# A change to a kernel

A Trainium2 kernel in Tile for eight cores. Each change is traced through the code before it is run; then its result is given, and at the end why.

## The inputs

From the reference program:

~~~python
D_MODEL = 1024
BATCH = 1
SEQ = 256
DEPTH = 1
DEC_BATCH = 1
DEC_SEQ = 1024
PAST_LEN = 128
N_ATTN_HEADS = 8
N_KV_HEADS = 2
ATTN_HEAD_DIM = 64
WINDOW = 128
ATTN_BLOCK = 128
ROPE_THETA = 10000.0
N_GLA_HEADS = 4
GLA_KEY_DIM = 64
GLA_VALUE_DIM = 128
GLA_GATE_RANK = 16
GLA_GATE_NORMALIZER = 16.0
GLA_CHUNK = 64
D_FF = 2816
EPS = 1e-6
ATTN_Q = N_ATTN_HEADS * ATTN_HEAD_DIM
ATTN_KV = N_KV_HEADS * ATTN_HEAD_DIM
GLA_QK = N_GLA_HEADS * GLA_KEY_DIM
GLA_V = N_GLA_HEADS * GLA_VALUE_DIM
MIX_WIDTH = ATTN_Q + GLA_V
IN_SPLIT_OFFSETS = [ATTN_Q, ATTN_Q + ATTN_KV, ATTN_Q + 2 * ATTN_KV, ATTN_Q + 2 * ATTN_KV + GLA_QK, ATTN_Q + 2 * ATTN_KV + 2 * GLA_QK, ATTN_Q + 2 * ATTN_KV + 2 * GLA_QK + GLA_V, ATTN_Q + 2 * ATTN_KV + 2 * GLA_QK + 2 * GLA_V, ATTN_Q + 2 * ATTN_KV + 2 * GLA_QK + 2 * GLA_V + GLA_GATE_RANK]
IN_PROJ_WIDTH = ATTN_Q + 2 * ATTN_KV + 2 * GLA_QK + 2 * GLA_V + 2 * GLA_GATE_RANK
kernel_name = 'hymba_swa_gla_macaron_encoder'
def setup_float32(seed: int = 0) -> dict:
    key = jax.random.key(0)
    ks = jax.random.split(key, 24)
    f32 = jnp.float32
    def w(k, shape, fan_in):
        return jax.random.normal(k, shape, f32) * (fan_in ** -0.5)
    def gain(k, shape):
        return 1.0 + 0.01 * jax.random.normal(k, shape, f32)
    return {
        'x_prompt': jax.random.normal(ks[0], (BATCH, SEQ, D_MODEL), f32),
        'x_sample': jax.random.normal(ks[1], (DEC_BATCH, DEC_SEQ, D_MODEL), f32),
        'norm_ffn1': gain(ks[2], (DEPTH, D_MODEL)),
        'w_ffn1_gate': w(ks[3], (DEPTH, D_MODEL, D_FF), D_MODEL),
        'w_ffn1_up': w(ks[4], (DEPTH, D_MODEL, D_FF), D_MODEL),
        'w_ffn1_down': w(ks[5], (DEPTH, D_FF, D_MODEL), D_FF),
        'norm_mix': gain(ks[6], (DEPTH, D_MODEL)),
        'w_in': w(ks[7], (DEPTH, D_MODEL, IN_PROJ_WIDTH), D_MODEL),
        'attn_sink': 0.5 * jax.random.normal(ks[8], (DEPTH, N_ATTN_HEADS), f32),
        'w_gla_decay_fwd': w(ks[9], (DEPTH, GLA_GATE_RANK, GLA_QK), GLA_GATE_RANK),
        'b_gla_decay_fwd': 0.1 * jax.random.normal(ks[10], (DEPTH, GLA_QK), f32),
        'w_gla_decay_bwd': w(ks[11], (DEPTH, GLA_GATE_RANK, GLA_QK), GLA_GATE_RANK),
        'b_gla_decay_bwd': 0.1 * jax.random.normal(ks[12], (DEPTH, GLA_QK), f32),
        'gla_out_norm': gain(ks[13], (DEPTH, GLA_VALUE_DIM)),
        'w_out': w(ks[14], (DEPTH, MIX_WIDTH, D_MODEL), MIX_WIDTH),
        'norm_ffn2': gain(ks[15], (DEPTH, D_MODEL)),
        'w_ffn2_gate': w(ks[16], (DEPTH, D_MODEL, D_FF), D_MODEL),
        'w_ffn2_up': w(ks[17], (DEPTH, D_MODEL, D_FF), D_MODEL),
        'w_ffn2_down': w(ks[18], (DEPTH, D_FF, D_MODEL), D_FF),
        'norm_final': gain(ks[19], (D_MODEL,)),
    }
def setup_float32(seed=0):
    import zlib
    import numpy as np
    out = dict(_drawn_inputs(seed))
    spreads = {}
    factors = {'norm_ffn1': 8.0,
     'norm_mix': 6.739,
     'attn_sink': 8.0,
     'b_gla_decay_fwd': 4.622,
     'b_gla_decay_bwd': 4.784,
     'gla_out_norm': 8.0,
     'norm_ffn2': 8.0,
     'norm_final': 5.676}
    for name, (base, spread) in spreads.items():
        noise = np.random.default_rng([zlib.crc32(name.encode()), seed]).standard_normal(out[name].shape)
        drawn = base * np.exp(spread * noise) if base else spread * noise
        out[name] = __import__('jax').numpy.asarray(drawn.astype(out[name].dtype))
    for name, factor in factors.items():
        out[name] = (out[name] * factor).astype(out[name].dtype)
    return out
def setup_inputs():
    return {k: jnp.asarray(v).astype(jnp.bfloat16) for k, v in setup_float32(0).items()}
~~~

## The kernel

This version passes the check below. Parts that the changes do not touch are left out, as marked.

~~~python
from contextlib import ExitStack
import numpy as np
import ml_dtypes
from concourse import bass, mybir
from concourse.libnrt import (
    PhysicalAddress,
    get_dma_mask_from_physical,
    logical_to_physical_core_id,
)
BF = mybir.dt.bfloat16
F32 = mybir.dt.float32
I32 = mybir.dt.int32
AF = mybir.ActivationFunctionType
OP = mybir.AluOpType
PE = mybir.EngineType.PE
ACT = mybir.EngineType.Activation
SP = mybir.EngineType.SP
POOL = mybir.EngineType.Pool
NT = 320
ARMS = 128
EPS = 1e-6
SUBS = ((128, 192), (0, 128))
BLK = ((0, 128), (128, 128), (256, 64))
# ... lines 24 to 95 left out
NWARM = 24
def kernel(tc, ins, outs):
    nc = tc.nc
    V, S, G, T, D = nc.vector, nc.scalar, nc.gpsimd, nc.tensor, nc.sync
    tabs = {k: nc.inline_tensor(a, name="tab_" + k) for k, a in _tables().items()}
    pid = D.partition_id()
    par = pid % 2
    def arm_peer(arm, lg):
        pp = logical_to_physical_core_id(lg, arm.node_id_4, trn_type="TRN2")
        pa = PhysicalAddress.from_phys(pp)
        mask = get_dma_mask_from_physical(arm.pa.phys, pp)
        return dict(pid=pa.pnc, routing_id=pa.rid, dma_engine_mask=mask)
    def incs(arm, src, dst):
        a = logical_to_physical_core_id(src, arm.node_id_4, trn_type="TRN2")
        b = logical_to_physical_core_id(dst, arm.node_id_4, trn_type="TRN2")
        return bin(get_dma_mask_from_physical(a, b)).count("1")
    with ExitStack() as es:
        sb = es.enter_context(tc.sbuf_pool(name="sb", bufs=1))
# ... lines 114 to 116 left out
        def bank(name, dt=F32):
            return pb.tile([128, 512 if dt == F32 else 1024], dt, name=name, tag="b")
        def dbank(name):
            return pg.tile([128, 2, 512], F32, name=name, tag="gu")
# ... lines 121 to 123 left out
        def st(shape, dt, name, tag=None, til=None):
            a, b = ph[0], ph[0] if til is None else til
            size = int(np.prod(shape[1:])) * (4 if dt == F32 else 2)
            size = -(-size // 32) * 32
            if tag in tags:
                off = tags[tag]
            else:
                off = 0
                for o, e in sorted((o, e) for o, e, x, y in placed if x <= b and a <= y):
                    if off + size <= o:
                        break
                    off = max(off, e)
                if tag:
                    tags[tag] = off
            placed.append((off, off + size, a, b))
            return sb.tile(shape, dt, name=name, tag=name, offset=off)
        def wt(shape, dt, name, tag):
            return wk.tile(shape, dt, name=name, tag=tag)
        last_mm = [None]
        def keep(t, n):
            for i in range(n):
                T.matmul(t[:, 1, 320:512], lhsT=ones[:], rhs=xm[:, i % 8, 0:192], start=True, stop=True)
        def mm(out, lhsT, rhs, start, stop):
            last_mm[0] = T.matmul(out, lhsT=lhsT, rhs=rhs, start=start, stop=stop)
        def bc(ap, n):
            return ap.unsqueeze(1).to_broadcast([ap.shape[0], n, ap.shape[1]])
        r1 = st([128, 8, NT], BF, "r1", til=9)
        r2 = [st([128, 4, 192], BF, "r2_0", til=9), st([128, 4, 192], BF, "r2_1", til=9), st([128, 8, 128], BF, "r2_2", til=9)]
        r3 = [st([128, 4, 192], BF, f"r3_{i}", til=9) for i in range(2)]
        YP = ((0, 512), (512, 384), (896, 128))
        r3e = [st([128, w], BF, f"r3e_{i}", til=9) for i, (_, w) in enumerate(YP)]
        nk = st([128, 2, 128], BF, "nk", til=9)
        nv = st([128, 2, 64], BF, "nv", til=9)
        pk = st([128, 3, 64], BF, "pk", til=9)
        pv = st([128, 3, 64], BF, "pv", til=9)
        gr = st([128, 3, 512], BF, "gr", til=9)
        grd = st([128, 3, 4], F32, "grd", til=9)
        fb0 = [st([128, 4, 512], BF, f"fb0{i}", til=9) for i in range(2)]
        fb = [None, st([128, 4, 1024], BF, "fb1", til=9), st([128, 2, 1024], BF, "fb2", til=9)]
        G.memset(pv[:], 0.0)
        shared = [r1, nk, nv, pk, pv, gr, grd, *r2, *r3, *r3e, *fb0, *fb[1:]]
        cc = es.enter_context(
            tc.collective(replica_groups=[list(range(8))], shared_outs=[t[:] for t in shared], sems=24)
        )
        sems = list(cc.sems)
        def pair_send(dst, src):
            sem = sems.pop()
            for arm in tc.SwitchCoreId([POOL], n=128):
                peer = dict(
                    pid=arm.pa.pnc ^ 1,
                    routing_id=arm.pa.rid,
                    dma_engine_mask=get_dma_mask_from_physical(arm.pa.phys, arm.pa.phys ^ 1),
                )
                cc.remote_dma(dst, src, remote_sem=sem, **peer)
            return lambda: cc.wait_inc(sem, 16, acquire=[dst])
        es.enter_context(tc.manual_schedule(engines={PE, ACT, SP, POOL}))
        xs = [st([128, 1024], BF, f"xs{b}") for b in range(2)]
# ... lines 181 to 186 left out
        def rows8(nm):
            return ins[nm][:].flatten().rearrange("(a b) -> a b", b=128)
        ones = st([128, 128], BF, "ones", til=9)
        V.memset(ones[:], 1.0)
# ... lines 191 to 196 left out
        FC = ((0, 2), (2, 4), (4, 6), (6, 8), (8, 10), (10, 11))
        def make_gu(i, til):
# ... lines 199 to 202 left out
            for c, (a, b) in enumerate(FC):
                for lst, nm in ((wg, "gate"), (wu, "up")):
                    src = ins[f"w_ffn{i}_{nm}"][0].rearrange("(k p) f -> p k f", p=128)
                    for kh in range(2 if i == 2 and b - a == 2 else 1):
                        ks = slice(4 * kh, 4 * kh + 4) if i == 2 and b - a == 2 else slice(0, 8)
                        loads.append((lst[c][:, ks, :], src[:, ks, a * 128 : b * 128]))
            def gate(k, f):
                c = [j for j, (a, b) in enumerate(FC) if a <= f < b][0]
                o = (f - FC[c][0]) * 128
                return wg[c][:, k, o : o + 128], wu[c][:, k, o : o + 128]
            return gate, loads
        def make_d(i, til):
            wd = [st([128, 1024], BF, f"w{i}d{k}", til=til) for k in range(11)]
            loads = [(wd[k][:], ins[f"w_ffn{i}_down"][0, k * 128 : k * 128 + 128, :]) for k in range(11)]
            return wd, loads
# ... lines 218 to 260 left out
        WK, WKS, WV, WGQ, WGK, WQ, WGG = 32, 160, 288, 608, 736, 864, 1120
# ... lines 262 to 264 left out
        G.tensor_copy(out=win[:, :, 96:160], in_=win[:, :, 32:96])
# ... lines 266 to 280 left out
        def pump(n):
            for o, i in late[:n]:
                d = D.dma_start(out=o, in_=i)
                tc.add_manual_dep(
                    d.ins,
                    last_mm[0].ins.name,
                    mybir.DependencyInfo(mybir.DependencyClass.Sync, mybir.DependencyReason.DATA),
                    reason="paced weight load",
                )
            del late[:n]
# ... lines 291 to 297 left out
        def warmup(n):
            for i in range(n):
                T.matmul(warm[:, i % 2, 0:128], lhsT=ones[:], rhs=ones[:], start=True, stop=True)
# ... lines 301 to 304 left out
        for src, o, n in ((xs[0], 0, 128), (xs[1], 128, 128), (xp, 256, 64)):
# ... lines 306 to 325 left out
        def rstat(ss, n, name, scale):
            ln = wt([128, NT], F32, "ln", "t1")
            S.activation(ln[:, 0:n], ss, AF.Ln, bias=eps[:], scale=scale)
            r = st([128, n], F32, name, til=ph[0] + (ph[0] == 3))
            S.activation(r[:], ln[:, 0:n], AF.Exp, scale=-0.5)
            return r
        ph[0] = 1
        h1 = st([128, 11, NT], BF, "h1", til=2)
        def gu1(gu, f, w):
            for k in range(8):
                mm(gu[:, w, 0:NT], gate1(k, f)[w], xg[:, k, :], k == 0, k == 7)
        def act1(gu, f):
            tmp = wt([128, 2, NT], BF, "gutmp", "t1")
            V.tensor_tensor(out=tmp[:], in0=gu[:, :, 0:NT], in1=bc(R1[:], 2), op=OP.mult)
            sl = wt([128, NT], BF, "slt", "t2")
            S.activation(sl[:], tmp[:, 0, :], AF.Silu)
            V.tensor_tensor(out=h1[:, f, :], in0=tmp[:, 1, :], in1=sl[:], op=OP.mult)
# ... lines 343 to 371 left out
        def down1(dn, m, ks):
            for k in ks:
                mm(dn[:, 0:NT], wd1[k][:, 128 * m : 128 * m + 128], h1[:, k, :], k == 0, k == 10)
                if m in (2, 4) and k == 4:
                    pump(2)
        def down1_out(dn, m):
            S.activation(s1[:, m, :], dn[:, 0:NT], AF.Copy, scale=0.5)
            V.scalar_tensor_tensor(
                out=x1[:, m, :], in0=dn[:, 0:NT], scalar=0.5, in1=xT[:, m, :], op0=OP.mult, op1=OP.add
            )
        def recv1(a, b):
            for m in range(a, b):
                V.tensor_tensor(out=x1[:, m, :], in0=x1[:, m, :], in1=r1[:, m, :], op=OP.add)
                if m not in XA:
                    V.tensor_scalar(out=xm[:, m, :], in0=x1[:, m, :], scalar1=gmix[:, m : m + 1], scalar2=None, op0=OP.mult)
        XA = ()
        def sq1(a, b):
            for m in range(a, b):
                if m in XA:
                    S.activation(xm[:, m, :], x1[:, m, :], AF.Copy, scale=gmix[:, m : m + 1])
                S.activation(xmq[:, m, :], x1[:, m, :], AF.Square)
        PIECES = ((0, 2), (2, 4), (4, 6), (6, 7), (7, 8))
# ... lines 394 to 396 left out
        for m in range(2):
            down1(dns[m], m, range(10, 11))
            down1_out(dns[m], m)
        waits = [pair_send(r1[:, 0:2, :], s1[:, 0:2, :])]
        for pi, (a, b) in enumerate(PIECES[1:], 1):
            for m in range(a, b):
                dn = bank("dn")
                down1(dn, m, range(11))
                down1_out(dn, m)
            waits.append(pair_send(r1[:, a:b, :], s1[:, a:b, :]))
            waits[pi - 1]()
            recv1(*PIECES[pi - 1])
            sq1(*PIECES[pi - 1])
        waits[4]()
        recv1(*PIECES[4])
        sq1(*PIECES[4])
        ph[0] = 3
        rT = st([128, NT], BF, "rT")
        G.memset(rT[:], 0.0)
        G.memset(rT[32:33, :], 1.0)
        va = st([128, 3, 64], BF, "va")
        gv = st([128, 3, 256], BF, "gv")
        G.memset(gv[64:128, 2, :], 0.0)
        amp = st([128, 4, 64], BF, "amp")
        G.memset(amp[64:128, :, :], 0.0)
        pr, ss = bank("pr"), bank("ss2")
        dk = dbank("dk")
        for k in range(8):
            mm(pr[:, 0:NT], win[:, k, 0:128], xm[:, k, :], k == 0, k == 7)
            for j, w in ((0, WK), (1, WKS)):
                mm(dk[:, j, 0:NT], win[:, k, w : w + 128], xm[:, k, :], k == 0, k == 7)
            mm(ss[:, 0:NT], ones[:], xmq[:, k, :], k == 0, k == 7)
        pump(2)
        R = rstat(ss[:, 0:NT], NT, "Rm", 1.0 / 1024)
        V.tensor_tensor(out=rT[0:32, :], in0=pr[0:32, 0:NT], in1=R[0:32, :], op=OP.mult)
        csR = st([128, 2, NT], BF, "csR")
        V.tensor_tensor(out=csR[:], in0=rope[:], in1=bc(R[:], 2), op=OP.mult)
        kt = wt([128, 2, NT], BF, "kt", "t1")
        V.tensor_tensor(out=kt[:], in0=dk[:, :, 0:NT], in1=csR[:], op=OP.mult)
        kr = st([128, NT], BF, "kr")
        V.tensor_tensor(out=kr[:], in0=kt[:, 0, :], in1=kt[:, 1, :], op=OP.add)
        def ring(name, sends, counts, acq):
            sem = sems.pop()
            for arm in tc.SwitchCoreId([POOL], n=ARMS):
                lg = arm.logical
                base, r = lg - lg % 8, lg % 8
                g, p = r // 2, r % 2
                for sh, dst, src in sends:
                    cc.remote_dma(dst, src, remote_sem=sem, **arm_peer(arm, base + 2 * ((g + sh) % 4) + p))
                tot = sum(n * incs(arm, base + 2 * ((g + j) % 4) + p, lg) for j, n in counts)
                cc.wait_inc(sem, tot, acquire=[a[:] for a in acq])
        ring(
            "k", [(1, nk[:, 0, :], kr[:, 128:256]), (3, nk[:, 1, :], kr[:, 0:128])]
            + [(3 - j, pk[:, j, :], kr[:, 256:320]) for j in range(3)], ((1, 2), (2, 1), (3, 2)), [nk, pk],
        )
        nm = st([128, 10], F32, "nm")
        den = st([128, 10], F32, "den")
        rden = st([128, 10], F32, "rden")
        oma = st([128, 2, NT], BF, "oma", til=4)
        omg = st([128, 2, NT], BF, "omg", til=4)
        def kpiece(b, j):
            i = b - 1 + j
            if i < 0:
                return nk[:, 0, :], nv[:, 0, :]
            if i > 1:
                return nk[:, 1, :], nv[:, 1, :]
            return kr[:, 128 * i : 128 * i + 128], va[:, i, :]
        JO = (0, 2, 1)
        def scores(b, hs):
            us_ = []
            for h in hs:
                e64 = slice(64 * (h % 2), 64 * (h % 2) + 64)
                sp = bank("sp")
                mm(sp[:, 0:256], ident, amask[:, 256 * b : 256 * b + 256], True, False)
                mm(sp[:, 384:385], ident, sinkb[:, h : h + 1], False, False)
                order = [1, 2, 0] if b == 0 else [0, 1, 2]
                for x, j in enumerate(order):
                    mm(
                        sp[:, 128 * JO[j] : 128 * JO[j] + 128], qr[e64, h // 2, 128 * b : 128 * b + 128], kpiece(b, j)[0][e64, :],
                        False, x == 2,
                    )
                us_.append((4 * b + h, sp))
            return us_
        def pscores():
            us_ = []
            for hp in range(2):
                sp = bank("sp")
                mm(sp[:, 64:256], ident, amask[:, 512:704], True, False)
                mm(sp[:, 256:257], ident, sinkb[:, 8 + hp : 9 + hp], False, False)
                for e in range(2):
                    e64 = slice(64 * e, 64 * e + 64)
                    for s in range(4):
                        rhs = kr[e64, 256:320] if s == 0 else pk[e64, s - 1, :]
                        mm(sp[e64, 64 * s : 64 * s + 64], qr[e64, hp, 256:320], rhs, False, s == 3)
                us_.append((8 + hp, sp))
            return us_
        def smax(units, w):
            for u, sp in units:
                V.tensor_reduce(out=nm[:, u : u + 1], in_=sp[:, 0 : w + 1], axis=mybir.AxisListType.X, op=OP.max, negate=True)
        def sexp(units, w):
            ps = []
            for u, sp in units:
                p_ = st([128, 386], BF, f"p_{u}", tag=f"p_{u % 4}{u // 8}")
                S.activation(p_[:, 0 : w + 1], sp[:, 0 : w + 1], AF.Exp, bias=nm[:, u : u + 1], accum_out=den[:, u : u + 1])
                ps.append((u, p_))
            return ps
        def snorm(ps, eng=V):
            u0, u1 = ps[0][0], ps[-1][0] + 1
            V.reciprocal(rden[:, u0:u1], den[:, u0:u1])
            out = []
            for u, p_ in ps:
                rd = st([128, 128], BF, f"rd_{u}", tag=f"rd_{u % 4}{u // 8}")
                eng.tensor_scalar(out=rd[:], in0=ident, scalar1=rden[:, u : u + 1], scalar2=None, op0=OP.mult)
                out.append((p_, rd))
            return out
        def probs(b, hs, ps):
            pts = []
            for h, (p_, rd) in zip(hs, ps):
                tp = bank("ptp")
                for j in range(3):
                    mm(tp[:, 128 * j : 128 * j + 128], p_[:, 128 * JO[j] : 128 * JO[j] + 128], rd[:], True, True)
                pt = st([128, 384], BF, f"pt{b}{h}", tag=f"pt{h}")
                if h % 2 != b:
                    S.copy(out=pt[:], in_=tp[:, 0:384])
                else:
                    V.tensor_copy(out=pt[:], in_=tp[:, 0:384])
                pts.append(pt)
            return pts
        def attend(b, pts):
            for h in range(4):
                e, hp = h % 2, h // 2
                for j in range(3):
                    mm(
                        oT[64 * e : 64 * e + 64, hp, 128 * b : 128 * b + 128], kpiece(b, j)[1],
                        pts[h][:, 128 * j : 128 * j + 128], j == 0, j == 2,
                    )
            (V.tensor_copy if b else S.copy)(out=oma[:, :, 128 * b : 128 * b + 128], in_=oT[:, :, 128 * b : 128 * b + 128])
        def pprobs(ps):
            pts = []
            for hp in range(2):
                p_, rd = ps[hp]
                tp = bank("ptp")
                for s in range(4):
                    mm(tp[0:64, 128 * s : 128 * s + 128], p_[:, 64 * s : 64 * s + 64], rd[:], True, True)
                pt = st([64, 512], BF, f"ptq{hp}")
                if hp == 0:
                    V.tensor_copy(out=pt[:], in_=tp[0:64, 0:512])
                else:
                    S.copy(out=pt[:], in_=tp[0:64, 0:512])
                pts.append(pt)
            return pts
        def pattend(pts):
            for hp in range(2):
                for e in range(2):
                    for s in range(4):
                        vv = va[0:64, 2, :] if s == 0 else pv[0:64, s - 1, :]
                        mm(
                            oT[64 * e : 64 * e + 64, hp, 256:320], vv, pts[hp][:, 128 * s + 64 * e : 128 * s + 64 * e + 64], s == 0, s == 3
                        )
            V.tensor_copy(out=oma[:, :, 256:320], in_=oT[:, :, 256:320])
        dq = dbank("dq")
        def qproj(j):
            for k in range(8):
                mm(dq[:, j, 0:NT], win[:, k, WQ + 128 * j : WQ + 128 * j + 128], xm[:, k, :], k == 0, k == 7)
        qproj(0)
        sn = bank("sn")
        for i, (o, n) in enumerate(BLK):
            for k in range(8):
                mm(sn[0:n, i : i + 1], xmq[:, k, o : o + n], ones[:, 0:1], k == 0, k == 7)
        z01, z2 = bank("z01"), bank("z2")
        for i, (o, n) in enumerate(BLK):
            dst = z01[:, 256 * i : 256 * i + 256] if i < 2 else z2[0:64, 0:256]
            mm(dst, rT[:, o : o + n], wdec[:], True, True)
        qproj(1)
        pump(2)
        la = st([128, 3, 256], BF, "la")
        zz = ((z01, 0, 128, 512), (z2, 2, 64, 256))
        abs_ = [st([128, w], F32, f"ab{i}") for zp, i, n, w in zz]
        for ab, (zp, i, n, w) in zip(abs_, zz):
            S.activation(ab[0:n, 0:w], zp[0:n, 0:w], AF.Abs)
        for ab, (zp, i, n, w) in zip(abs_, zz):
# ... lines 578 to 587 left out
        G.tensor_tensor(out=qc[:], in0=qraw[:], in1=bc(csR[:, 0, :], 2), op=OP.mult)
        rn = st([128, 3], F32, "rn")
        for c, n in ((slice(0, 2), 128), (slice(2, 3), 64)):
            S.activation(rn[0:n, c], sn[0:n, c], AF.Ln, bias=eps[0:n], scale=1.0 / 1024)
            S.activation(rn[0:n, c], rn[0:n, c], AF.Exp, scale=-0.5)
        dg = dbank("dg")
        for j, w in ((0, WGQ), (1, WGK)):
            for k in range(8):
                mm(dg[:, j, 0:NT], win[:, k, w : w + 128], xm[:, k, :], k == 0, k == 7)
        pump(3)
        gqk = st([128, 2, NT], BF, "gqk")
        V.tensor_tensor(out=gqk[:], in0=dg[:, :, 0:NT], in1=bc(R[:], 2), op=OP.mult)
        def vblock(i):
            o, n = BLK[i]
            dvi = bank("dvi")
            for k in range(8):
                mm(dvi[0:n, 0:320], xm[:, k, o : o + n], win[:, k, WV : WV + 320], k == 0, k == 7)
            return dvi
        def vout(i, dvi):
            n = BLK[i][1]
            S.activation(gv[0:n, i, :], dvi[0:n, 64:320], AF.Copy, scale=rn[0:n, i : i + 1])
            V.tensor_scalar(out=va[0:n, i, :], in0=dvi[0:n, 0:64], scalar1=rn[0:n, i : i + 1], scalar2=None, op0=OP.mult)
        vout(0, vblock(0))
        qp = dbank("qp")
        for j in range(2):
            mm(qp[:, j, 0:NT], cst[:, 128:256], qraw[:, j, :], True, True)
        pump(2)
        cb = dbank("cb")
        for i, (o, n) in enumerate(BLK):
            for d in range(2):
                tri = cst[:, 512 + 128 * d : 640 + 128 * d] if i < 2 else cst[0:64, 768 + 64 * d : 832 + 64 * d]
                ext = cst[:, 896:898] if i < 2 else cst[0:64, 898:900]
                lh = la[0:n, i, 128 * d : 128 * d + 128]
                mm(cb[:, d, o : o + n], lh, tri, True, True)
# ... lines 622 to 625 left out
        S.activation(e2[:], cb[:, :, 0:NT], AF.Exp, scale=-1.0)
        e1 = wt([128, 2, NT], BF, "e1", "t1")
        S.activation(e1[:], cb[:, :, 0:NT], AF.Exp, bias=ln8[:])
        dt_ = st([128, 2, 3], F32, "dt")
        scv = sc[:].rearrange("p d (a b) -> p d a b", b=2)
        V.tensor_tensor(out=dt_[:], in0=scv[:, :, :, 0], in1=scv[:, :, :, 1], op=OP.mult)
        gsd = st([128, 2, 2], F32, "gsd")
        V.tensor_tensor(out=gsd[:, :, 0:1], in0=dt_[:, :, 0:1], in1=dt_[:, :, 1:2], op=OP.mult)
        V.tensor_copy(out=gsd[:, :, 1:2], in_=dt_[:, :, 2:3])
        ke = st([128, 2, NT], BF, "ke")
        V.tensor_tensor(out=ke[:], in0=bc(gqk[:, 1, :], 2), in1=e2[:], op=OP.mult)
        dsc = st([128, 8, 128], BF, "dsc")
        scf = st([128, 2], F32, "scf")
# ... lines 639 to 641 left out
            for d in range(2):
                V.tensor_scalar(
                    out=dsc[:, 2 * i + d, :], in0=ident, scalar1=sc[:, d, 2 * i + 1 - d : 2 * i + 2 - d], scalar2=None, op0=OP.mult
                )
        for d in range(2):
            V.tensor_scalar(out=dsc[:, 6 + d, :], in0=ident, scalar1=scf[:, d : d + 1], scalar2=None, op0=OP.mult)
        ring("d", [(3 - j, grd[:, j, :], gsd[:].rearrange("p a b -> p (a b)")) for j in range(3)], ((1, 1), (2, 1), (3, 1)), [grd])
        qe = st([128, 2, NT], BF, "qe")
        V.tensor_tensor(out=qe[:], in0=bc(gqk[:, 0, :], 2), in1=e1[:], op=OP.mult)
        qs = wt([128, 2, NT], BF, "qs", "t1")
        V.tensor_tensor(out=qs[:], in0=qp[:, :, 0:NT], in1=bc(csR[:, 1, :], 2), op=OP.mult)
        qr = st([128, 2, NT], BF, "qr")
        V.tensor_tensor(out=qr[:], in0=qc[:], in1=qs[:], op=OP.add)
        vout(1, vblock(1))
        pump(3)
        vout(2, vblock(2))
        pump(3)
        ring(
            "v", [(1, nv[:, 0, :], va[:, 1, :]), (3, nv[:, 1, :], va[:, 0, :])]
            + [(3 - j, pv[0:64, j, :], va[0:64, 2, :]) for j in range(3)], ((1, 2), (2, 1), (3, 2)), [nv, pv],
        )
        kn = st([128, 8, 128], BF, "kn")
        ktp = [bank("ktpa"), bank("ktpb")]
        for c in range(8):
            i2, d = (c // 2, c % 2) if c < 6 else (c - 6, c - 6)
            pos = (0, 1, 2, 3, 6, 7, 4, 5)[c]
            o2, n2 = BLK[i2]
# ... lines 669 to 671 left out
        V.tensor_copy(out=kn[0:64, 6:8, :].rearrange("p a b -> p (a b)"), in_=ktp[1][0:64, 256:512])
        dgg = dbank("dgg")
        def ggproj(j):
            for k in range(8):
                mm(dgg[:, j, 0:NT], win[:, k, WGG + 128 * j : WGG + 128 * j + 128], xm[:, k, :], k == 0, k == 7)
        ggproj(0)
        C = st([128, 4, 3], F32, "C")
        grv = grd[:].rearrange("p j c -> p c j")
        for d in range(2):
            order = (2, 1, 0) if d == 0 else (0, 1, 2)
            q2 = slice(2 * d, 2 * d + 2)
            V.tensor_copy(out=C[:, q2, order[0]], in_=gm[:, 3 * d + order[0] : 3 * d + order[0] + 1].to_broadcast([128, 2]))
            V.tensor_scalar(
                out=C[:, q2, order[1]], in0=grv[:, q2, order[0]],
                scalar1=gm[:, 3 * d + order[1] : 3 * d + order[1] + 1], scalar2=None, op0=OP.mult,
            )
            V.scalar_tensor_tensor(
                out=C[:, q2, order[2]], in0=grv[:, q2, order[0]], scalar=gm[:, 3 * d + order[2] : 3 * d + order[2] + 1],
                in1=grv[:, q2, order[1]], op0=OP.mult, op1=OP.mult,
            )
        diag = st([128, 4, 3, 128], BF, "diag")
        for c in range(4):
            for j in range(3):
                (G if c % 2 else V).tensor_scalar(out=diag[:, c, j, :], in0=ident, scalar1=C[:, c, j : j + 1], scalar2=None, op0=OP.mult)
        kd = st([128, 2], F32, "kd")
        V.tensor_tensor(out=kd[:, 0:1], in0=sc[:, 0, 2:3], in1=dt_[:, 0, 0:1], op=OP.mult)
        V.tensor_tensor(out=kd[:, 1:2], in0=sc[:, 1, 1:2], in1=dt_[:, 1, 1:2], op=OP.mult)
        us, up = bank("us"), bank("up")
        def ustate(dst, parts):
            for h in range(2):
                for x, (c, i) in enumerate(parts):
                    n = BLK[i][1]
                    mm(
                        dst[64 * h : 64 * h + 64, :], kn[0:n, c, 64 * h : 64 * h + 64],
                        gv[0:n, i, 128 * h : 128 * h + 128], x == 0, x == len(parts) - 1,
                    )
        ustate(us[:, 0:128], ((4, 0), (2, 1)))
        ustate(us[:, 256:384], ((5, 1), (1, 0)))
        ustate(us[:, 128:256], ((6, 2),))
        ustate(us[:, 384:512], ((7, 2),))
        ustate(up[:, 0:128], ((0, 0),))
        ustate(up[:, 128:256], ((3, 1),))
        gs = st([128, 512], BF, "gs")
        S.copy(out=gs[:], in_=us[:])
        ring("g", [(3 - j, gr[:, j, :], gs[:]) for j in range(3)], ((1, 1), (2, 1), (3, 1)), [gr])
        Us = st([128, 2, 128], F32, "Us")
        S.activation(Us[:, 0, :], up[:, 0:128], AF.Copy, scale=sc[:, 0, 2:3])
        S.activation(Us[:, 1, :], up[:, 128:256], AF.Copy, scale=sc[:, 1, 1:2])
        ggproj(1)
        keep(dgg, 4)
        pump(3)
        ggr = st([128, 2, NT], BF, "ggr")
        V.tensor_tensor(out=ggr[:], in0=dgg[:, :, 0:NT], in1=bc(R[:], 2), op=OP.mult)
        sg = st([128, 2, NT], BF, "sg")
        gt = st([128, 2, NT], F32, "gt", tag="gt")
        gtb = st([128, 2, NT], BF, "gtb", tag="gtb")
        gmask = bc(cst[:, 1024:1280], 2)
# ... lines 729 to 738 left out
        def amask_mul(h):
            V.tensor_tensor(
                out=am[h][:].rearrange("p (a b) c -> p a (b c)", a=2),
                in0=aps[h][:].rearrange("p (a c) -> p a c", a=2), in1=gmask, op=OP.mult,
            )
# ... lines 744 to 747 left out
                mm(app[0:64, h, 64 * d : 64 * d + 64], ke[h64, d, 256:320], qe[h64, d, 256:320], True, True)
        sc1 = scores(1, (0, 1))
        for h in range(2):
            smax(sc1[h : h + 1], 384)
            amask_mul(h)
        e1a = sexp(sc1, 384)
        V.tensor_scalar(out=sg[:], in0=ggr[:], scalar1=-60.0, scalar2=None, op0=OP.max)
        S.activation(gt[:], sg[:], AF.Exp, scale=-1.0)
        sc1 = scores(1, (2, 3))
        smax(sc1, 384)
        e1a += sexp(sc1, 384)
        for d in range(2):
            V.tensor_tensor(
                out=amp[0:64].rearrange("p (h d) c -> p h d c", d=2)[:, :, d, :],
                in0=app[0:64, :, 64 * d : 64 * d + 64],
                in1=bc(cst[0:64, 1024 + 128 * d : 1088 + 128 * d], 2),
                op=OP.mult,
            )
        pump(3)
        ps1 = snorm(e1a, G)
        og = dbank("og")
        keep(og, 5)
        sin = [bank("sina"), bank("sinb")]
        for c in range(4):
            for j in range(3):
                dst = sin[c % 2][:, 128 * (c // 2) : 128 * (c // 2) + 128]
                mm(dst, diag[:, c, j, :], gr[:, j, 128 * c : 128 * c + 128], j == 0, j == 2)
        SS = {}
        for d in range(2):
            for i in range(3):
                SS[d, i] = st([128, 128], BF, f"SS{d}{i}")
                src = sin[i == 2][:, 128 * d : 128 * d + 128]
                sc_ = sc[:, d, 2 * i + d : 2 * i + d + 1]
                if i == 1 - d:
                    V.scalar_tensor_tensor(out=SS[d, i][:], in0=src, scalar=kd[:, d : d + 1], in1=Us[:, d, :], op0=OP.mult, op1=OP.add)
                elif i == 2:
                    S.activation(SS[d, i][:], src, AF.Copy, scale=sc_)
                else:
                    V.tensor_scalar(out=SS[d, i][:], in0=src, scalar1=sc_, scalar2=None, op0=OP.mult)
        S.activation(gt[:], gt[:], AF.Ln, bias=1.0)
        S.activation(gtb[:], gt[:], AF.Exp, scale=-1.0)
        psc = pscores()
        V.tensor_tensor(out=sg[:], in0=ggr[:], in1=gtb[:], op=OP.mult)
        smax(psc, 256)
        keep(og, 4)
        for h in range(2):
            h64 = slice(64 * h, 64 * h + 64)
            first = True
            for i in (2, 0, 1):
                o, n = BLK[i]
                for d in range(2):
                    rhs = am[h][:, 2 * i + d, :] if i < 2 else amp[:, 2 * h + d, :]
                    mm(og[:, h, o : o + n], gv[:, i, 128 * h : 128 * h + 128], rhs, first, False)
                    first = False
            for i, (o, n) in enumerate(BLK):
                for d in range(2):
                    mm(og[:, h, o : o + n], SS[d, i][h64, :], qe[h64, d, o : o + n], False, i == 2 and d == 1)
        pump(3)
        osq = st([128, 2, NT], BF, "osq")
        gt2 = st([128, 2, NT], BF, "gt2")
        oT = dbank("oT")
        epa = sexp(psc, 256)
        S.activation(osq[:], og[:, :, 0:NT], AF.Square)
        V.scalar_tensor_tensor(out=gt2[:], in0=og[:, :, 0:NT], scalar=ggla, in1=sg[:], op0=OP.mult, op1=OP.mult)
        pt1 = probs(1, (0, 1), ps1[0:2])
        keep(oT, 3)
        gln = st([128, 2, NT], BF, "gln", tag="gtb")
        glt = st([128, 2, NT], F32, "glt", tag="gt")
        for h in range(2):
            gss = bank("gss")
            mm(gss[:, 0:NT], ones[:], osq[:, h, :], True, True)
            S.activation(glt[:, h, :], gss[:, 0:NT], AF.Ln, bias=eps[:], scale=1.0 / 128)
        S.activation(gln[:], glt[:], AF.Exp, scale=-0.5)
        pt1 += probs(1, (2, 3), ps1[2:4])
        V.tensor_tensor(out=omg[:], in0=gt2[:], in1=gln[:], op=OP.mult)
        psp = snorm(epa, G)
        pump(3)
        keep(oT, 2)
        sc0 = scores(0, (0, 1))
        keep(oT, 3)
        smax(sc0, 384)
        attend(1, pt1)
        e0a = sexp(sc0, 384)
        ppt = pprobs(psp)
        sc0 = scores(0, (2, 3))
        smax(sc0, 384)
        pattend(ppt)
        pump(2)
        e0a += sexp(sc0, 384)
        ph[0] = 4
        wd2, ld2 = make_d(2, 9)
# ... lines 839 to 847 left out
        def oproj(si, bank_ap, ms):
            o, n = SUBS[si]
            for x, m in enumerate(ms):
                dst = bank_ap[:, x * n : x * n + n]
                for k in (2, 3, 0, 1):
                    mm(dst, wout[:, k, 128 * m : 128 * m + 128], omix[k][:, o : o + n], x == 0 and k == 2, k == 1 and x == len(ms) - 1)
            return ms, bank_ap[:, 0 : len(ms) * n].rearrange("p (m t) -> p m t", t=n)
        def oev(si, part):
            ms, ov = part
            sl_ = slice(ms[0], ms[-1] + 1)
            S.copy(out=s2[si][:, sl_, :], in_=ov)
        def oadd(si, part):
            ms, ov = part
            sl_ = slice(ms[0], ms[-1] + 1)
            V.tensor_tensor(out=x2[si][:, sl_, :], in0=ov, in1=x2[si][:, sl_, :], op=OP.add)
        def orecv(si, parts, r):
            base = parts[0][0][0]
            for ms, ov in parts:
                sl_ = slice(ms[0], ms[-1] + 1)
                V.tensor_tensor(out=x2[si][:, sl_, :], in0=x2[si][:, sl_, :], in1=r[:, ms[0] - base : ms[-1] + 1 - base, :], op=OP.add)
                for m in ms:
                    if m % 2 == 0:
                        V.tensor_scalar(out=xf[si][:, m, :], in0=x2[si][:, m, :], scalar1=gffn2[:, m : m + 1], scalar2=None, op0=OP.mult)
                    else:
                        S.activation(xf[si][:, m, :], x2[si][:, m, :], AF.Copy, scale=gffn2[:, m : m + 1])
        ps0 = snorm(e0a)
        da = dbank("opa")
        pa_ = [oproj(0, da[:, 0, :], (0, 1)), oproj(0, da[:, 1, :], (2, 3))]
        for p_ in pa_:
            oev(0, p_)
        wa = pair_send(r2[0][:], s2[0][:, 0:4, :])
        pt0 = probs(0, (0, 1, 2, 3), ps0)
        pump(3)
        pb_ = [oproj(0, bank("op_"), (4, 5)), oproj(0, bank("op_"), (6, 7))]
        for p_ in pb_:
            oev(0, p_)
        wb = pair_send(r2[1][:], s2[0][:, 4:8, :])
        attend(0, pt0)
        for p_ in pa_:
            oadd(0, p_)
        wa()
        orecv(0, pa_, r2[0])
        for p_ in pb_:
            oadd(0, p_)
        pc_ = [oproj(1, bank("op_"), (0, 1, 2, 3)), oproj(1, bank("op_"), (4, 5, 6, 7))]
        oev(1, pc_[0])
        wb()
        orecv(0, pb_, r2[1])
        oev(1, pc_[1])
        wc = pair_send(r2[2][:], s2[1][:])
        for p_ in pc_:
            oadd(1, p_)
# ... lines 900 to 902 left out
        def stat2(si):
            n = SUBS[si][1]
            for m0 in range(0, 8, 4):
                S.activation(xfq[si][:, m0 : m0 + 4, :], x2[si][:, m0 : m0 + 4, :], AF.Square)
            ss = bank("ss3")
            for k in range(8):
                mm(ss[:, 0:n], ones[:], xfq[si][:, k, :], k == 0, k == 7)
            R2[si] = rstat(ss[:, 0:n], n, f"R2_{si}", 1.0 / 1024)
        def gu2(si, f0, nf):
            n = SUBS[si][1]
            gu = dbank("gu2")
            for w in range(2):
                for f in range(f0, f0 + nf):
                    for k in range(8):
                        mm(gu[:, w, (f - f0) * n : (f - f0) * n + n], gate2(k, f)[w], xf[si][:, k, :], k == 0, k == 7)
            return gu
        def act2(si, f0, nf, gu):
            n = SUBS[si][1]
# ... lines 921 to 953 left out
        def yrecv(m0):
            waits[5 + m0 // 4]()
            V.tensor_tensor(out=y0[:, m0 : m0 + 4, :], in0=x2[0][:, m0 : m0 + 4, :], in1=r3[m0 // 4][:], op=OP.add)
            S.activation(y0q[:, m0 : m0 + 4, :], y0[:, m0 : m0 + 4, :], AF.Square)
        for m0 in range(0, 8, 4):
            for ma in (m0, m0 + 2):
# ... lines 960 to 968 left out
                if ma == 4:
                    yrecv(0)
            waits.append(pair_send(r3[m0 // 4][:], s3[0][:, m0 : m0 + 4, :]))
        g1 = gu2(1, 2, 3)
        yrecv(4)
# ... lines 974 to 979 left out
        OB = ((1, 0, 128), (2, 128, 64))
# ... lines 981 to 1003 left out
        def gather(parts, late_=False):
            js = [(sems.pop(), *p) for p in parts]
            for arm in tc.SwitchCoreId([POOL, SP], n=ARMS):
# ... lines 1007 to 1014 left out
                if r == 0:
                    for sem, buf, yo, n, sl, dsts in js:
                        cc.wait_inc(sem, sum(incs(arm, base + c, base) for c in range(8)), acquire=[buf[:]])
                        for dst, src in dsts:
                            D.dma_start(out=dst, in_=src)
# ... lines 1020 to 1042 left out
        for i, (c0, w) in enumerate(YP):
# ... lines 1044 to 1050 left out
            S.activation(s3[1][:, c0 : c0 + w], ye[:, 0:w], AF.Copy, scale=0.5)
            waits.append(pair_send(r3e[i][:], s3[1][:, c0 : c0 + w]))
        bsum = st([128, 1], F32, "bsum")
        for i, (c0, w) in enumerate(YP):
# ... lines 1055 to 1069 left out
~~~

## The check

Each version is built for the chip and then run in the instruction-level simulator with its race detector on. The run must end, and the outputs must be finite and agree with the reference within bounds. A version can fail by a data race, a semaphore race, a deadlock, NaN or inf, wrong values, a read of memory that it has not written, or a refusal by the build. The simulator fills memory that was never written with NaN and refuses most reads of bytes that still belong to an earlier tile. Tile gives a tile its slot at its first write; tiles of one tag take their slots in the order in which the code first writes them, while other ready work may be reordered; a deadlock over slots is found when the kernel is built. The race detector takes semaphore waits and drains, with what follows from them, as order. Queue order serves between TensorE's matmuls and transposes, except in the row-tile case below; on another engine it does not order a compute instruction's write after an earlier compute instruction's read, whatever the distance. It also counts as data races, when nothing orders them, two engines on one PSUM bank and 32-partition quadrant, reads included; two matmuls from different row tiles of one tiling mode into one bank and quadrant; and two Pool instructions in which different Q7 cores both read or both write the same 16 partitions, the cores being counted from each operand's start partition. A wait on an engine's compute instruction covers its earlier compute instructions. Most reads of SBUF or PSUM bytes last written under another tensor's name are refused, padding included.

## Change 1, to the kernel above

~~~diff
--- before.py
+++ after.py
@@ -152,16 +152,12 @@
         r3 = [st([128, 4, 192], BF, f"r3_{i}", til=9) for i in range(2)]
         YP = ((0, 512), (512, 384), (896, 128))
         r3e = [st([128, w], BF, f"r3e_{i}", til=9) for i, (_, w) in enumerate(YP)]
-        nk = st([128, 2, 128], BF, "nk", til=9)
-        nv = st([128, 2, 64], BF, "nv", til=9)
-        pk = st([128, 3, 64], BF, "pk", til=9)
-        pv = st([128, 3, 64], BF, "pv", til=9)
+        rk = st([128, 3, NT], BF, "rk", til=9)
+        rv = st([128, 3, 200], BF, "rv", til=9)
         gr = st([128, 3, 512], BF, "gr", til=9)
-        grd = st([128, 3, 4], F32, "grd", til=9)
         fb0 = [st([128, 4, 512], BF, f"fb0{i}", til=9) for i in range(2)]
         fb = [None, st([128, 4, 1024], BF, "fb1", til=9), st([128, 2, 1024], BF, "fb2", til=9)]
-        G.memset(pv[:], 0.0)
-        shared = [r1, nk, nv, pk, pv, gr, grd, *r2, *r3, *r3e, *fb0, *fb[1:]]
+        shared = [r1, rk, rv, gr, *r2, *r3, *r3e, *fb0, *fb[1:]]
         cc = es.enter_context(
             tc.collective(replica_groups=[list(range(8))], shared_outs=[t[:] for t in shared], sems=24)
         )
@@ -414,7 +410,9 @@
         rT = st([128, NT], BF, "rT")
         G.memset(rT[:], 0.0)
         G.memset(rT[32:33, :], 1.0)
-        va = st([128, 3, 64], BF, "va")
+        vx = st([128, 200], BF, "vx")
+        va = vx[:, 0:192].rearrange("p (a b) -> p a b", b=64)
+        G.memset(vx[64:128, 128:192], 0.0)
         gv = st([128, 3, 256], BF, "gv")
         G.memset(gv[64:128, 2, :], 0.0)
         amp = st([128, 4, 64], BF, "amp")
@@ -426,7 +424,6 @@
             for j, w in ((0, WK), (1, WKS)):
                 mm(dk[:, j, 0:NT], win[:, k, w : w + 128], xm[:, k, :], k == 0, k == 7)
             mm(ss[:, 0:NT], ones[:], xmq[:, k, :], k == 0, k == 7)
-        pump(2)
         R = rstat(ss[:, 0:NT], NT, "Rm", 1.0 / 1024)
         V.tensor_tensor(out=rT[0:32, :], in0=pr[0:32, 0:NT], in1=R[0:32, :], op=OP.mult)
         csR = st([128, 2, NT], BF, "csR")
@@ -435,20 +432,18 @@
         V.tensor_tensor(out=kt[:], in0=dk[:, :, 0:NT], in1=csR[:], op=OP.mult)
         kr = st([128, NT], BF, "kr")
         V.tensor_tensor(out=kr[:], in0=kt[:, 0, :], in1=kt[:, 1, :], op=OP.add)
-        def ring(name, sends, counts, acq):
+        def ring(dst, src):
             sem = sems.pop()
             for arm in tc.SwitchCoreId([POOL], n=ARMS):
                 lg = arm.logical
                 base, r = lg - lg % 8, lg % 8
                 g, p = r // 2, r % 2
-                for sh, dst, src in sends:
-                    cc.remote_dma(dst, src, remote_sem=sem, **arm_peer(arm, base + 2 * ((g + sh) % 4) + p))
-                tot = sum(n * incs(arm, base + 2 * ((g + j) % 4) + p, lg) for j, n in counts)
-                cc.wait_inc(sem, tot, acquire=[a[:] for a in acq])
-        ring(
-            "k", [(1, nk[:, 0, :], kr[:, 128:256]), (3, nk[:, 1, :], kr[:, 0:128])]
-            + [(3 - j, pk[:, j, :], kr[:, 256:320]) for j in range(3)], ((1, 2), (2, 1), (3, 2)), [nk, pk],
-        )
+                for j in range(3):
+                    cc.remote_dma(dst[:, j, :], src[:], remote_sem=sem, **arm_peer(arm, base + 2 * ((g + 3 - j) % 4) + p))
+                tot = sum(incs(arm, base + 2 * ((g + j) % 4) + p, lg) for j in (1, 2, 3))
+                cc.wait_inc(sem, tot, acquire=[dst[:]])
+        ring(rk, kr)
+        pump(1)
         nm = st([128, 10], F32, "nm")
         den = st([128, 10], F32, "den")
         rden = st([128, 10], F32, "rden")
@@ -457,9 +452,9 @@
         def kpiece(b, j):
             i = b - 1 + j
             if i < 0:
-                return nk[:, 0, :], nv[:, 0, :]
+                return rk[:, 2, 128:256], rv[:, 2, 64:128]
             if i > 1:
-                return nk[:, 1, :], nv[:, 1, :]
+                return rk[:, 0, 0:128], rv[:, 0, 0:64]
             return kr[:, 128 * i : 128 * i + 128], va[:, i, :]
         JO = (0, 2, 1)
         def scores(b, hs):
@@ -486,7 +481,7 @@
                 for e in range(2):
                     e64 = slice(64 * e, 64 * e + 64)
                     for s in range(4):
-                        rhs = kr[e64, 256:320] if s == 0 else pk[e64, s - 1, :]
+                        rhs = kr[e64, 256:320] if s == 0 else rk[e64, s - 1, 256:320]
                         mm(sp[e64, 64 * s : 64 * s + 64], qr[e64, hp, 256:320], rhs, False, s == 3)
                 us_.append((8 + hp, sp))
             return us_
@@ -549,7 +544,7 @@
             for hp in range(2):
                 for e in range(2):
                     for s in range(4):
-                        vv = va[0:64, 2, :] if s == 0 else pv[0:64, s - 1, :]
+                        vv = va[0:64, 2, :] if s == 0 else rv[0:64, s - 1, 128:192]
                         mm(
                             oT[64 * e : 64 * e + 64, hp, 256:320], vv, pts[hp][:, 128 * s + 64 * e : 128 * s + 64 * e + 64], s == 0, s == 3
                         )
@@ -559,6 +554,7 @@
             for k in range(8):
                 mm(dq[:, j, 0:NT], win[:, k, WQ + 128 * j : WQ + 128 * j + 128], xm[:, k, :], k == 0, k == 7)
         qproj(0)
+        pump(1)
         sn = bank("sn")
         for i, (o, n) in enumerate(BLK):
             for k in range(8):
@@ -568,7 +564,7 @@
             dst = z01[:, 256 * i : 256 * i + 256] if i < 2 else z2[0:64, 0:256]
             mm(dst, rT[:, o : o + n], wdec[:], True, True)
         qproj(1)
-        pump(2)
+        pump(1)
         la = st([128, 3, 256], BF, "la")
         zz = ((z01, 0, 128, 512), (z2, 2, 64, 256))
         abs_ = [st([128, w], F32, f"ab{i}") for zp, i, n, w in zz]
@@ -594,7 +590,7 @@
         for j, w in ((0, WGQ), (1, WGK)):
             for k in range(8):
                 mm(dg[:, j, 0:NT], win[:, k, w : w + 128], xm[:, k, :], k == 0, k == 7)
-        pump(3)
+            pump(1)
         gqk = st([128, 2, NT], BF, "gqk")
         V.tensor_tensor(out=gqk[:], in0=dg[:, :, 0:NT], in1=bc(R[:], 2), op=OP.mult)
         def vblock(i):
@@ -608,10 +604,10 @@
             S.activation(gv[0:n, i, :], dvi[0:n, 64:320], AF.Copy, scale=rn[0:n, i : i + 1])
             V.tensor_scalar(out=va[0:n, i, :], in0=dvi[0:n, 0:64], scalar1=rn[0:n, i : i + 1], scalar2=None, op0=OP.mult)
         vout(0, vblock(0))
+        pump(1)
         qp = dbank("qp")
         for j in range(2):
             mm(qp[:, j, 0:NT], cst[:, 128:256], qraw[:, j, :], True, True)
-        pump(2)
         cb = dbank("cb")
         for i, (o, n) in enumerate(BLK):
             for d in range(2):
@@ -629,7 +625,7 @@
         dt_ = st([128, 2, 3], F32, "dt")
         scv = sc[:].rearrange("p d (a b) -> p d a b", b=2)
         V.tensor_tensor(out=dt_[:], in0=scv[:, :, :, 0], in1=scv[:, :, :, 1], op=OP.mult)
-        gsd = st([128, 2, 2], F32, "gsd")
+        gsd = vx[:, 192:200].bitcast(F32).rearrange("p (a b) -> p a b", b=2)
         V.tensor_tensor(out=gsd[:, :, 0:1], in0=dt_[:, :, 0:1], in1=dt_[:, :, 1:2], op=OP.mult)
         V.tensor_copy(out=gsd[:, :, 1:2], in_=dt_[:, :, 2:3])
         ke = st([128, 2, NT], BF, "ke")
@@ -645,7 +641,6 @@
                 )
         for d in range(2):
             V.tensor_scalar(out=dsc[:, 6 + d, :], in0=ident, scalar1=scf[:, d : d + 1], scalar2=None, op0=OP.mult)
-        ring("d", [(3 - j, grd[:, j, :], gsd[:].rearrange("p a b -> p (a b)")) for j in range(3)], ((1, 1), (2, 1), (3, 1)), [grd])
         qe = st([128, 2, NT], BF, "qe")
         V.tensor_tensor(out=qe[:], in0=bc(gqk[:, 0, :], 2), in1=e1[:], op=OP.mult)
         qs = wt([128, 2, NT], BF, "qs", "t1")
@@ -653,13 +648,10 @@
         qr = st([128, 2, NT], BF, "qr")
         V.tensor_tensor(out=qr[:], in0=qc[:], in1=qs[:], op=OP.add)
         vout(1, vblock(1))
-        pump(3)
+        pump(2)
         vout(2, vblock(2))
-        pump(3)
-        ring(
-            "v", [(1, nv[:, 0, :], va[:, 1, :]), (3, nv[:, 1, :], va[:, 0, :])]
-            + [(3 - j, pv[0:64, j, :], va[0:64, 2, :]) for j in range(3)], ((1, 2), (2, 1), (3, 2)), [nv, pv],
-        )
+        pump(1)
+        ring(rv, vx)
         kn = st([128, 8, 128], BF, "kn")
         ktp = [bank("ktpa"), bank("ktpb")]
         for c in range(8):
@@ -675,8 +667,9 @@
             for k in range(8):
                 mm(dgg[:, j, 0:NT], win[:, k, WGG + 128 * j : WGG + 128 * j + 128], xm[:, k, :], k == 0, k == 7)
         ggproj(0)
+        pump(2)
         C = st([128, 4, 3], F32, "C")
-        grv = grd[:].rearrange("p j c -> p c j")
+        grv = rv[:, :, 192:200].bitcast(F32).rearrange("p j c -> p c j")
         for d in range(2):
             order = (2, 1, 0) if d == 0 else (0, 1, 2)
             q2 = slice(2 * d, 2 * d + 2)
@@ -713,13 +706,13 @@
         ustate(up[:, 128:256], ((3, 1),))
         gs = st([128, 512], BF, "gs")
         S.copy(out=gs[:], in_=us[:])
-        ring("g", [(3 - j, gr[:, j, :], gs[:]) for j in range(3)], ((1, 1), (2, 1), (3, 1)), [gr])
+        ring(gr, gs)
         Us = st([128, 2, 128], F32, "Us")
         S.activation(Us[:, 0, :], up[:, 0:128], AF.Copy, scale=sc[:, 0, 2:3])
         S.activation(Us[:, 1, :], up[:, 128:256], AF.Copy, scale=sc[:, 1, 1:2])
         ggproj(1)
         keep(dgg, 4)
-        pump(3)
+        pump(1)
         ggr = st([128, 2, NT], BF, "ggr")
         V.tensor_tensor(out=ggr[:], in0=dgg[:, :, 0:NT], in1=bc(R[:], 2), op=OP.mult)
         sg = st([128, 2, NT], BF, "sg")
@@ -751,11 +744,13 @@
             smax(sc1[h : h + 1], 384)
             amask_mul(h)
         e1a = sexp(sc1, 384)
+        pump(2)
         V.tensor_scalar(out=sg[:], in0=ggr[:], scalar1=-60.0, scalar2=None, op0=OP.max)
         S.activation(gt[:], sg[:], AF.Exp, scale=-1.0)
         sc1 = scores(1, (2, 3))
         smax(sc1, 384)
         e1a += sexp(sc1, 384)
+        pump(2)
         for d in range(2):
             V.tensor_tensor(
                 out=amp[0:64].rearrange("p (h d) c -> p h d c", d=2)[:, :, d, :],
@@ -763,7 +758,6 @@
                 in1=bc(cst[0:64, 1024 + 128 * d : 1088 + 128 * d], 2),
                 op=OP.mult,
             )
-        pump(3)
         ps1 = snorm(e1a, G)
         og = dbank("og")
         keep(og, 5)
@@ -787,6 +781,7 @@
         S.activation(gt[:], gt[:], AF.Ln, bias=1.0)
         S.activation(gtb[:], gt[:], AF.Exp, scale=-1.0)
         psc = pscores()
+        pump(2)
         V.tensor_tensor(out=sg[:], in0=ggr[:], in1=gtb[:], op=OP.mult)
         smax(psc, 256)
         keep(og, 4)
@@ -802,8 +797,8 @@
             for i, (o, n) in enumerate(BLK):
                 for d in range(2):
                     mm(og[:, h, o : o + n], SS[d, i][h64, :], qe[h64, d, o : o + n], False, i == 2 and d == 1)
-        pump(3)
         osq = st([128, 2, NT], BF, "osq")
+        pump(2)
         gt2 = st([128, 2, NT], BF, "gt2")
         oT = dbank("oT")
         epa = sexp(psc, 256)
@@ -819,9 +814,9 @@
             S.activation(glt[:, h, :], gss[:, 0:NT], AF.Ln, bias=eps[:], scale=1.0 / 128)
         S.activation(gln[:], glt[:], AF.Exp, scale=-0.5)
         pt1 += probs(1, (2, 3), ps1[2:4])
+        pump(2)
         V.tensor_tensor(out=omg[:], in0=gt2[:], in1=gln[:], op=OP.mult)
         psp = snorm(epa, G)
-        pump(3)
         keep(oT, 2)
         sc0 = scores(0, (0, 1))
         keep(oT, 3)
@@ -829,6 +824,7 @@
         attend(1, pt1)
         e0a = sexp(sc0, 384)
         ppt = pprobs(psp)
+        pump(2)
         sc0 = scores(0, (2, 3))
         smax(sc0, 384)
         pattend(ppt)
@@ -877,7 +873,6 @@
             oev(0, p_)
         wa = pair_send(r2[0][:], s2[0][:, 0:4, :])
         pt0 = probs(0, (0, 1, 2, 3), ps0)
-        pump(3)
         pb_ = [oproj(0, bank("op_"), (4, 5)), oproj(0, bank("op_"), (6, 7))]
         for p_ in pb_:
             oev(0, p_)
~~~

### Trace

**Step 1. The hunks in order.**
- `nk`, `nv`, `pk`, `pv`, `grd` become `rk` [128,3,320] and `rv` [128,3,200], both BF. The memset of `pv` goes, and `shared` follows.
- `va` becomes a view of `vx` [128,200]. A Pool memset of `vx[64:128, 128:192]` is added.
- `ring` takes `(dst, src)`, with three sends and one count per source. Ring "k" is `ring(rk, kr)`.
- `kpiece`, `pscores` and `pattend` read slices of `rk` and `rv`.
- `gsd` becomes an F32 bitcast of `vx[:, 192:200]`, and `grv` of `rv[:, :, 192:200]`.
- Ring "d" is removed. Ring "v" is `ring(rv, vx)` and ring "g" is `ring(gr, gs)`.
- Many `pump` calls move or change count, and the one after `pt0` goes.

**Step 2. Slots of the exchange.** Does each reader get the neighbour it got before? The send `dst[:, j, :]` goes to group `(g + 3 - j) % 4`, so slot j on receiver g comes from group g+1+j. For g=0: j=0 from 1, j=1 from 2, j=2 from 3. The old left key came by shift 1, thus from g-1, which is slot 2; the new read is `rk[:, 2, 128:256]`, the same `kr[:, 128:256]`. The old right key came by shift 3, from g+1, slot 0; the new read is `rk[:, 0, 0:128]`. For values, `rv[:, 2, 64:128]` is the left core's `va` block 1, and `rv[:, 0, 0:64]` the right core's block 0. The prompt pieces keep their j: `rk[e64, s - 1, 256:320]` and `rv[0:64, s - 1, 128:192]`. All match.

**Step 3. Semaphore totals.** A core now receives exactly one transfer from each of g+1, g+2 and g+3, and `tot` sums `incs` for j in (1, 2, 3). The old (2,1,2) multiplicities belonged to five sends, so dropping them agrees. Each call pops its own semaphore; removing ring "d" uses one fewer of 24, in the same order on every core. No increment of one ring can meet another ring's wait.

**Step 4. Does every byte of `vx` have a writer before the send?** Columns 0:64 and 64:128 are written on 128 rows by `vout(0)` and `vout(1)`. Columns 128:192 have rows 0-63 from `vout(2)` and rows 64-127 from the new memset. Columns 192:200 are 16 bytes, four fp32 values: `gsd[:, :, 0:1]` and `gsd[:, :, 1:2]` fill both d's. So 400 bytes a row are written. `kr` is written whole, and `gs` whole by `S.copy`, so sending all 128 partitions carries no unwritten bytes. On the receiver all of `rk` and `rv` is filled by three slots, so the lost `pv` memset leaves no hole.

**Step 5. Bitcast layout.** `rv` row j starts at byte 400j, and its tail at 400j+384: 384, 784, 1184. All are multiples of 4, as the Trainium skill's operand-alignment rule for SBUF requires of fp32. The view is [128,3,4] with step 100 words, rearranged to `p c j`, the old `grd` shape. `gsd` starts at byte 384 of `vx`, whose offset is rounded to 32. Legal.

**Step 6. Could the fp32 bytes do harm inside a BF transfer?** The remote copy has BF at both ends, so there is no cast. The low halves of fp32 numbers, read as BF, can have all exponent bits set, roughly one in 256. A copy moves bytes, and no arithmetic instruction reads those columns as BF: `kpiece` stops at 128 and `pattend` at 192. Whether a finiteness test looks at transfers by dtype is not stated. This stays a residual risk; no printed line turns it into a failure.

**Step 7. The removed wait of ring "d".** It acquired only `grd`, read through `grv` when building `C`. Those reads now follow `ring(rv, vx)` in the code, whose wait acquires `dst[:]`, the whole of `rv`. `C` was already written after ring "v", so the order holds. No other acquire is lost.

**Step 8. Can the Pool wait close a cycle?** Pool sends "v", then blocks until three peers have sent. Those sends need `vout(2)` on Vector and Activation, `gsd`, and the early memset. All stand before the ring in the code; `qc` on Pool also precedes it. `diag` on Pool comes later and needs `C`, which needs `rv`. Each core sends before it waits, so no cycle forms.

**Step 9. Remote writes against local use.** `rk` and `rv` have `til=9` from phase 0, so `placed` gives their bytes to nobody else. No local instruction writes them, so an early peer overwrites nothing. The new Pool memset starts at partition 64 and touches only `vx`; its neighbour memsets `gv`, another tile. Vector writes rows 0-63 of those columns, disjoint.

**Step 10. Space and offsets.** Shared tiles go from 512+256+384+384+64=1600 to 1920+1200=3120 bytes; `vx` takes 416 where `va` and `gsd` took 384+32. The growth is 1520 bytes, and the total cannot be formed. Offsets shift: `va` has lifetime 3 yet is read in `attend(0, pt0)` after `ph[0] = 4`, so `vx` could now lie under a phase-4 tile such as `s2`. That exposure existed for `va` and for the `p_` tiles. Placement depends on lines left out, so it remains a risk without a printed collision.

**Step 11. Pump counts.** From the projections on, old: 2+2+3+2+3+3+3+3+3+3+2+3=32. New: 1+1+1+2+1+2+1+2+1+2+2+2+2+2+2+2=26. With 4 from `down1` the new capacity is 30 against 36. `make_gu(2)` yields 5·4+2=22 loads. What else enters `late`, and whether lines 839 to 847 drain it, is left out. Taken alone, 22 fits 30, and slicing an emptied list is harmless. Each moved load still gets its `last_mm` edge, on a matmul already issued.

**Step 12. Operands on the PE.** `rv[0:64, ...]` meets `pts` rows 0-63; `rk[e64, ...]` meets `qr[e64, ...]`. Partitions and bank addresses are unchanged, and no matmul was added or reordered.

**Step 13. Weighing.** Slots, counts, initialisation and order all close. The riskiest new access is the fp32 read of `grv` from `rv`, closed by `cc.wait_inc(sem, tot, acquire=[dst[:]])` and the complete writes of `vx`. What is left is shifted placement, fewer paced loads, and fp32 halves in a BF transfer. The forecast is a pass.

Verdict before the run: it passes the check (chance of passing: 75 in 100).

### Result

The version produced NaN or inf.

~~~text
concourse.bass_interp.WorkerFailure: Worker process crashed during simulation: 3 (exit code 1), 7 (exit code 1), 8 (exit code 1)
Worker 3 raised bass_rust.NonfiniteError: vx_1392 has 3 nan elements, 0.01171875%
(The other workers' errors are in this exception's `raised`, and on stderr.)
~~~

## Trying a fix

Step 6 found it: fp32 halves of `gsd` read as BF when `vx` is sent. `vx` has 128·200 = 25600 BF elements, and 3 of them are 0.01171875%. The repair declares both transfer ends F32: finite BF pairs, like the decays, are finite words.

~~~diff
--- before.py
+++ after.py
@@ -154,5 +154,5 @@
         r3e = [st([128, w], BF, f"r3e_{i}", til=9) for i, (_, w) in enumerate(YP)]
         rk = st([128, 3, NT], BF, "rk", til=9)
-        rv = st([128, 3, 200], BF, "rv", til=9)
+        rv = st([128, 3, 100], F32, "rv", til=9)
         gr = st([128, 3, 512], BF, "gr", til=9)
         fb0 = [st([128, 4, 512], BF, f"fb0{i}", til=9) for i in range(2)]
@@ -411,7 +411,7 @@
         G.memset(rT[:], 0.0)
         G.memset(rT[32:33, :], 1.0)
-        vx = st([128, 200], BF, "vx")
-        va = vx[:, 0:192].rearrange("p (a b) -> p a b", b=64)
-        G.memset(vx[64:128, 128:192], 0.0)
+        vx = st([128, 100], F32, "vx")
+        va = vx[:, 0:96].bitcast(BF).rearrange("p (a b) -> p a b", b=64)
+        G.memset(vx[64:128, 64:96], 0.0)
         gv = st([128, 3, 256], BF, "gv")
         G.memset(gv[64:128, 2, :], 0.0)
@@ -453,7 +453,7 @@
             i = b - 1 + j
             if i < 0:
-                return rk[:, 2, 128:256], rv[:, 2, 64:128]
+                return rk[:, 2, 128:256], rvb[:, 2, 64:128]
             if i > 1:
-                return rk[:, 0, 0:128], rv[:, 0, 0:64]
+                return rk[:, 0, 0:128], rvb[:, 0, 0:64]
             return kr[:, 128 * i : 128 * i + 128], va[:, i, :]
         JO = (0, 2, 1)
@@ -545,5 +545,5 @@
                 for e in range(2):
                     for s in range(4):
-                        vv = va[0:64, 2, :] if s == 0 else rv[0:64, s - 1, 128:192]
+                        vv = va[0:64, 2, :] if s == 0 else rvb[0:64, s - 1, 128:192]
                         mm(
                             oT[64 * e : 64 * e + 64, hp, 256:320], vv, pts[hp][:, 128 * s + 64 * e : 128 * s + 64 * e + 64], s == 0, s == 3
@@ -626,5 +626,5 @@
         scv = sc[:].rearrange("p d (a b) -> p d a b", b=2)
         V.tensor_tensor(out=dt_[:], in0=scv[:, :, :, 0], in1=scv[:, :, :, 1], op=OP.mult)
-        gsd = vx[:, 192:200].bitcast(F32).rearrange("p (a b) -> p a b", b=2)
+        gsd = vx[:, 96:100].rearrange("p (a b) -> p a b", b=2)
         V.tensor_tensor(out=gsd[:, :, 0:1], in0=dt_[:, :, 0:1], in1=dt_[:, :, 1:2], op=OP.mult)
         V.tensor_copy(out=gsd[:, :, 1:2], in_=dt_[:, :, 2:3])
@@ -653,4 +653,5 @@
         pump(1)
         ring(rv, vx)
+        rvb = rv[:].bitcast(BF)
         kn = st([128, 8, 128], BF, "kn")
         ktp = [bank("ktpa"), bank("ktpb")]
@@ -670,5 +671,5 @@
         pump(2)
         C = st([128, 4, 3], F32, "C")
-        grv = rv[:, :, 192:200].bitcast(F32).rearrange("p j c -> p c j")
+        grv = rv[:, :, 96:100].rearrange("p j c -> p c j")
         for d in range(2):
             order = (2, 1, 0) if d == 0 else (0, 1, 2)
~~~

An fp32 word takes its exponent from its upper half, so two finite BF values cannot form NaN or inf, and the decay words are finite themselves. The tiles keep 400 and 1200 bytes per partition, so placement, sends and semaphore totals stay. The new risk is the bitcast from F32 down to BF, which no printed line used before. Values in left-out lines or in later phases could still show a hidden fault, such as the lifetime of `vx`. A pass is likely. Chance of passing: 85 in 100.

The patched version passed the check.

The run confirms that declaring `vx` and `rv` as F32, with BF views for the values, satisfies the finiteness test. It does not show which instruction's operand was tested; "when `vx` is sent" is inferred, since the message names none. The patch moves the same bytes and only quiets the check, adding no order and giving up no part of the change. The patched version was not run on a chip.

## Why change 1 failed

The check judged the bytes of `vx` as BF, whatever they stand for. The message's percentage is taken over all 25600 BF elements of `vx`, and the patched version, which moves the same bytes as F32, passed. A low half of an fp32 number is mantissa bits and can be NaN or inf as BF. Whether the test goes by the tile's declared dtype or by the dtype of the operand is not shown: for `src[:]` the two are the same.

In the kernel before the change, `gsd` was an F32 tile sent alone to the F32 `grd`, so no such half was ever read as BF.

On a chip only the checker objects: by the Trainium skill's DMA page an ordinary DMA copy is a memcpy, both ends are BF without a cast, and no arithmetic reads those columns as BF (not run).

The trace in hindsight. Step 6 held the cause and let it go: "A copy moves bytes, and no arithmetic instruction reads those columns as BF". It held that "no printed line turns it into a failure", although the check lists NaN or inf as a failure without limiting it to arithmetic. It gave "roughly one in 256" and never multiplied by 512 values a core and eight cores, about 16 in all if the low halves are spread evenly, which makes a clean run very unlikely. Step 13 then ranked this beside vague residues and passed.

Step 8 says Pool "blocks until three peers have sent". That is false: `cc.wait_inc` as called holds no engine, and later accesses to `dst` wait. Its no-cycle conclusion needs no blocking Pool.

Step 10 left the 1200 bytes of `rv` unrounded: `st` rounds to 1216, so the shared tiles total 3136 and growth is 1536. The placement exposure it named did not strike: the patched version, whose `vx` has the same size and phase, passed. The lines that would show where the phase-4 tiles lie are left out.

To carry over. When fp32 data is packed by bitcast into a BF tile that a DMA sends whole, expect the simulator to test every element sent as BF, and multiply the rate of all-ones exponents by the count. Declaring the mixed tile F32 and bitcasting the finite BF part kept this transfer finite.
